# Rescheduling the layer-1 prompt and sample dense stages against the expert-lookup units, with head routing and row transposes moved to match

A Trainium2 kernel in raw Bass, reviewed for correctness before it was run.

## The reference

~~~python
import math
import jax, jax.numpy as jnp
from jax import lax
import numpy as np
D_MODEL = 1024
BATCH = 1
SEQ = 128
DEPTH = 2
DEC_BATCH = 1
DEC_SEQ = 256
PAST_LEN = 128
GRID_W = 64
Q_BLOCK = 128
HD = 64
A_HEADS = 6
A_KV = 2
A_WIDTH = A_HEADS * HD
B_HEADS = 6
B_DK = 32
B_WIDTH = B_HEADS * 2 * B_DK
C_WIDTH = 256
D_MIX = A_WIDTH + B_WIDTH + C_WIDTH
SPLITS = (A_HEADS * HD, A_KV * HD, A_KV * HD,
          B_HEADS * 2 * B_DK, B_HEADS * 2 * B_DK, B_WIDTH,
          C_WIDTH, C_WIDTH, C_WIDTH)
D_PROJ = 640 + 1152 + 768
ROPE_BASE = 10000.0
EPS = 1e-6
P_HEADS = 8
N_KEYS = 128
N_EXPERTS = N_KEYS * N_KEYS
P_QDIM = 256
P_HALF = P_QDIM // 2
P_TOPK = 16
P_CHUNK = 128
kernel_name = "hymba_diffusion_peer_step"
def rms_norm(x, g):
    xf = x.astype(jnp.float32)
    y = xf * lax.rsqrt(jnp.mean(xf * xf, axis=-1, keepdims=True) + EPS)
    return y.astype(x.dtype) * g
def axial_rope_tables(n_tokens, dim):
    n_rows = n_tokens // GRID_W
    row = jnp.broadcast_to(jnp.arange(n_rows)[:, None], (n_rows, GRID_W)).reshape(-1)
    col = jnp.broadcast_to(jnp.arange(GRID_W)[None, :], (n_rows, GRID_W)).reshape(-1)
    quarter = dim // 4
    inv = ROPE_BASE ** (-jnp.arange(quarter, dtype=jnp.float32) / quarter)
    ang_r = row.astype(jnp.float32)[:, None] * inv
    ang_c = col.astype(jnp.float32)[:, None] * inv
    return (jnp.cos(ang_r), jnp.sin(ang_r), jnp.cos(ang_c), jnp.sin(ang_c))
def _rotate(x, cos, sin):
    x1, x2 = jnp.split(x, 2, axis=-1)
    return jnp.concatenate([x1 * cos - x2 * sin, x2 * cos + x1 * sin], axis=-1)
def apply_axial_rope(x, tables):
    cr, sr, cc, sc = tables
    extra = x.ndim - 3
    shp = lambda t: t.reshape(t.shape[:1] + (1,) * extra + t.shape[1:]).astype(x.dtype)
    xr, xc = jnp.split(x, 2, axis=-1)
    return jnp.concatenate([_rotate(xr, shp(cr), shp(sr)), _rotate(xc, shp(cc), shp(sc))], axis=-1)
def gqa_attention(q, k, v):
    b, s, h, d = q.shape
    kv = k.shape[2]
    g = h // kv
    nb = s // Q_BLOCK
    qb = q.reshape(b, nb, Q_BLOCK, kv, g, d).transpose(1, 0, 2, 3, 4, 5)
    scale = d ** -0.5
    def one_block(qblk):
        sc = jnp.einsum('bqkgd,blkd->bkgql', qblk, k).astype(jnp.float32) * scale
        p = jax.nn.softmax(sc, axis=-1).astype(v.dtype)
        return jnp.einsum('bkgql,blkd->bqkgd', p, v)
    o = lax.map(one_block, qb)
    return o.transpose(1, 0, 2, 3, 4, 5).reshape(b, s, h * d)
def diff_attention(q, k, v, lam):
    b, s, h, _, dk = q.shape
    nb = s // Q_BLOCK
    qb = q.reshape(b, nb, Q_BLOCK, h, 2, dk).transpose(1, 0, 2, 3, 4, 5)
    scale = dk ** -0.5
    def one_block(qblk):
        sc = jnp.einsum('bqhjd,blhjd->bhjql', qblk, k).astype(jnp.float32) * scale
        p = jax.nn.softmax(sc, axis=-1)
        a = (p[:, :, 0] - lam * p[:, :, 1]).astype(v.dtype)
        return jnp.einsum('bhql,blhe->bqhe', a, v)
    o = lax.map(one_block, qb)
    return o.transpose(1, 0, 2, 3, 4).reshape(b, s, h, v.shape[-1])
def short_conv_mixer(x_in, b_gate, c_gate, w, bias):
    u = c_gate * x_in
    s = u.shape[1]
    up = jnp.pad(u, ((0, 0), (1, 1), (0, 0)))
    y = up[:, :s] * w[0] + up[:, 1:s + 1] * w[1] + up[:, 2:] * w[2] + bias
    return b_gate * y
def peer_ffn(h, wq, sub_keys, u_tab, v_tab):
    b, s, d = h.shape
    x = h.reshape(-1, P_CHUNK, d)
    def one_chunk(xc):
        q = (xc @ wq).reshape(P_CHUNK, P_HEADS, 2, P_HALF)
        sc = jnp.einsum('thcd,hcnd->thcn', q, sub_keys).astype(jnp.float32)
        s1, i1 = lax.top_k(sc[:, :, 0], P_TOPK)
        s2, i2 = lax.top_k(sc[:, :, 1], P_TOPK)
        cand = (s1[..., :, None] + s2[..., None, :]).reshape(P_CHUNK, P_HEADS, P_TOPK * P_TOPK)
        cand_idx = (i1[..., :, None] * N_KEYS + i2[..., None, :]).reshape(P_CHUNK, P_HEADS, P_TOPK * P_TOPK)
        top_s, pos = lax.top_k(cand, P_TOPK)
        eidx = jnp.take_along_axis(cand_idx, pos, axis=-1)
        gate = jax.nn.softmax(top_s, axis=-1).astype(xc.dtype)
        u = jnp.take(u_tab, eidx, axis=0)
        act = jax.nn.gelu(jnp.einsum('thkd,td->thk', u, xc))
        vv = jnp.take(v_tab, eidx, axis=0)
        return jnp.einsum('thk,thkd->td', gate * act, vv)
    return lax.map(one_chunk, x).reshape(b, s, d)
def modulation(cond, ada_w, ada_b):
    m = jax.nn.silu(cond) @ ada_w + ada_b
    return jnp.split(m[:, None, :], 6, axis=-1)
def split_projection(h, w_in, qn_a, kn_a, qn_b, kn_b):
    b, s, _ = h.shape
    p = h @ w_in
    offsets = np.cumsum(np.array(SPLITS))[:-1].tolist()
    qa, ka, va, qb, kb, vb, ci, cb, cc = jnp.split(p, offsets, axis=-1)
    qa = rms_norm(qa.reshape(b, s, A_HEADS, HD), qn_a)
    ka = rms_norm(ka.reshape(b, s, A_KV, HD), kn_a)
    va = va.reshape(b, s, A_KV, HD)
    qb = rms_norm(qb.reshape(b, s, B_HEADS, 2, B_DK), qn_b)
    kb = rms_norm(kb.reshape(b, s, B_HEADS, 2, B_DK), kn_b)
    vb = vb.reshape(b, s, B_HEADS, 2 * B_DK)
    return qa, ka, va, qb, kb, vb, ci, cb, cc
def merge_mixers(oa, ob, oc, lam_init, subln_g, out_norm_a, out_norm_c, w_out):
    b, s = oa.shape[:2]
    ob = rms_norm(ob, subln_g) * (1.0 - lam_init)
    y = jnp.concatenate([rms_norm(oa, out_norm_a), ob.reshape(b, s, B_WIDTH),
                         rms_norm(oc, out_norm_c)], axis=-1)
    return y @ w_out
def setup_inputs(seed: int = 0) -> dict:
    key = jax.random.key(seed)
    ks = iter(jax.random.split(key, 40))
    nrm = lambda shape, scale=1.0: jax.random.normal(next(ks), shape, jnp.float32) * scale
    gain = lambda shape: 1.0 + 0.02 * jax.random.normal(next(ks), shape, jnp.float32)
    return {
        "x_prompt": nrm((BATCH, SEQ, D_MODEL)),
        "x_sample": nrm((DEC_BATCH, DEC_SEQ, D_MODEL)),
        "cache_a_k": nrm((DEC_BATCH, DEPTH, PAST_LEN, A_KV, HD)),
        "cache_a_v": nrm((DEC_BATCH, DEPTH, PAST_LEN, A_KV, HD)),
        "cache_b_k": nrm((DEC_BATCH, DEPTH, PAST_LEN, B_HEADS, 2, B_DK)),
        "cache_b_v": nrm((DEC_BATCH, DEPTH, PAST_LEN, B_HEADS, 2 * B_DK)),
        "c": nrm((DEC_BATCH, D_MODEL)),
        "c_ctx": nrm((D_MODEL,)),
        "ada_w": nrm((DEPTH, D_MODEL, 6 * D_MODEL), 0.5 * D_MODEL ** -0.5),
        "ada_b": nrm((DEPTH, 6 * D_MODEL), 0.02),
        "norm1_g": gain((DEPTH, D_MODEL)),
        "norm2_g": gain((DEPTH, D_MODEL)),
        "w_in": nrm((DEPTH, D_MODEL, D_PROJ), D_MODEL ** -0.5),
        "qn_a": gain((DEPTH, HD)),
        "kn_a": gain((DEPTH, HD)),
        "qn_b": gain((DEPTH, B_DK)),
        "kn_b": gain((DEPTH, B_DK)),
        "lam_q1": nrm((DEPTH, B_DK), 0.1),
        "lam_k1": nrm((DEPTH, B_DK), 0.1),
        "lam_q2": nrm((DEPTH, B_DK), 0.1),
        "lam_k2": nrm((DEPTH, B_DK), 0.1),
        "subln_g": gain((DEPTH, 2 * B_DK)),
        "out_norm_a": gain((DEPTH, A_WIDTH)),
        "out_norm_c": gain((DEPTH, C_WIDTH)),
        "conv_w": nrm((DEPTH, 3, C_WIDTH), 3 ** -0.5),
        "conv_b": nrm((DEPTH, C_WIDTH), 0.02),
        "w_out": nrm((DEPTH, D_MIX, D_MODEL), D_MIX ** -0.5),
        "peer_wq": nrm((DEPTH, D_MODEL, P_HEADS * P_QDIM), D_MODEL ** -0.5),
        "peer_keys": nrm((DEPTH, P_HEADS, 2, N_KEYS, P_HALF), P_HALF ** -0.5),
        "peer_u": nrm((DEPTH, N_EXPERTS, D_MODEL), D_MODEL ** -0.5),
        "peer_v": nrm((DEPTH, N_EXPERTS, D_MODEL), 1.0),
    }
def reference(x_prompt, x_sample, cache_a_k, cache_a_v, cache_b_k, cache_b_v, c, c_ctx,
              ada_w, ada_b, norm1_g, norm2_g, w_in, qn_a, kn_a, qn_b, kn_b,
              lam_q1, lam_k1, lam_q2, lam_k2, subln_g, out_norm_a, out_norm_c,
              conv_w, conv_b, w_out, peer_wq, peer_keys, peer_u, peer_v):
    n_lat = x_sample.shape[1]
    rope_a = axial_rope_tables(n_lat, HD)
    rope_b = axial_rope_tables(n_lat, B_DK)
    xp = x_prompt
    xs = x_sample
    new_ak, new_av, new_bk, new_bv = [], [], [], []
    for l in range(DEPTH):
        lam_init = 0.8 - 0.6 * math.exp(-0.3 * l)
        lam = (jnp.exp(jnp.sum((lam_q1[l] * lam_k1[l]).astype(jnp.float32)))
               - jnp.exp(jnp.sum((lam_q2[l] * lam_k2[l]).astype(jnp.float32))) + lam_init)
        sh1, sc1, g1, sh2, sc2, g2 = modulation(c_ctx[None, :], ada_w[l], ada_b[l])
        h = rms_norm(xp, norm1_g[l]) * (1.0 + sc1) + sh1
        qa, ka, va, qb, kb, vb, ci, cb, cc = split_projection(h, w_in[l], qn_a[l], kn_a[l], qn_b[l], kn_b[l])
        new_ak.append(ka)
        new_av.append(va)
        new_bk.append(kb)
        new_bv.append(vb)
        oa = gqa_attention(qa, ka, va)
        ob = diff_attention(qb, kb, vb, lam)
        oc = short_conv_mixer(ci, cb, cc, conv_w[l], conv_b[l])
        xp = xp + g1 * merge_mixers(oa, ob, oc, lam_init, subln_g[l], out_norm_a[l], out_norm_c[l], w_out[l])
        h = rms_norm(xp, norm2_g[l]) * (1.0 + sc2) + sh2
        xp = xp + g2 * peer_ffn(h, peer_wq[l], peer_keys[l], peer_u[l], peer_v[l])
        sh1, sc1, g1, sh2, sc2, g2 = modulation(c, ada_w[l], ada_b[l])
        h = rms_norm(xs, norm1_g[l]) * (1.0 + sc1) + sh1
        qa, ka, va, qb, kb, vb, ci, cb, cc = split_projection(h, w_in[l], qn_a[l], kn_a[l], qn_b[l], kn_b[l])
        qa = apply_axial_rope(qa, rope_a)
        ka = apply_axial_rope(ka, rope_a)
        qb = apply_axial_rope(qb, rope_b)
        kb = apply_axial_rope(kb, rope_b)
        ka_all = jnp.concatenate([ka, cache_a_k[:, l]], axis=1)
        va_all = jnp.concatenate([va, cache_a_v[:, l]], axis=1)
        kb_all = jnp.concatenate([kb, cache_b_k[:, l]], axis=1)
        vb_all = jnp.concatenate([vb, cache_b_v[:, l]], axis=1)
        oa = gqa_attention(qa, ka_all, va_all)
        ob = diff_attention(qb, kb_all, vb_all, lam)
        oc = short_conv_mixer(ci, cb, cc, conv_w[l], conv_b[l])
        xs = xs + g1 * merge_mixers(oa, ob, oc, lam_init, subln_g[l], out_norm_a[l], out_norm_c[l], w_out[l])
        h = rms_norm(xs, norm2_g[l]) * (1.0 + sc2) + sh2
        xs = xs + g2 * peer_ffn(h, peer_wq[l], peer_keys[l], peer_u[l], peer_v[l])
    new_a_k = jnp.stack(new_ak, axis=1)
    new_a_v = jnp.stack(new_av, axis=1)
    new_b_k = jnp.stack(new_bk, axis=1)
    new_b_v = jnp.stack(new_bv, axis=1)
    return (xp, xs, new_a_k, new_a_v, new_b_k, new_b_v)
_drawn_inputs = setup_inputs
def setup_inputs(seed=0):
    import zlib
    import numpy as np
    out = dict(_drawn_inputs(seed))
    spreads = {}
    factors = {'qn_a': 4.522,
     'kn_a': 2.785,
     'qn_b': 4.898,
     'lam_q1': 4.209,
     'lam_q2': 4.907,
     'lam_k2': 4.772,
     'subln_g': 3.103,
     'out_norm_a': 3.056,
     'out_norm_c': 3.379,
     'conv_b': 3.322,
     'cache_a_k': 8.0,
     'cache_a_v': 8.0}
    for name, (base, spread) in spreads.items():
        noise = np.random.default_rng([zlib.crc32(name.encode()), seed]).standard_normal(out[name].shape)
        drawn = base * np.exp(spread * noise) if base else spread * noise
        out[name] = __import__('jax').numpy.asarray(drawn.astype(out[name].dtype))
    for name, factor in factors.items():
        out[name] = (out[name] * factor).astype(out[name].dtype)
    return out
~~~

## The kernel before

This version passed the check below.

Parts that the change does not touch are left out, as marked.

~~~python
from contextlib import ExitStack
import numpy as np
import concourse.bass as bass
from concourse import mybir
F32 = mybir.dt.float32
U32 = mybir.dt.uint32
ALU = mybir.AluOpType
ACT = mybir.ActivationFunctionType
AXX = mybir.AxisListType.X
P = 128
DM = 1024
KC = DM // P
DEPTH = 2
T = 3
COND = (1, 0, 0)
P_TILES, S_TILES = (0,), (1, 2)
EPS = 1e-6
HD, DK = 64, 32
A_HEADS, A_KV, B_HEADS, CW = 6, 2, 6, 256
AW, BW = A_HEADS * HD, B_HEADS * HD
QA, KA, VA = 0, AW, AW + A_KV * HD
QB = VA + A_KV * HD
KB, VB = QB + BW, QB + 2 * BW
CI = VB + BW
CB, CC = CI + CW, CI + 2 * CW
DPROJ = CC + CW
GA, GB = (VA - QA) // HD, (VB - QB) // DK
N_KEYS = 128
P_HEADS, TOPK = 8, 16
N_EXPERTS = N_KEYS * N_KEYS
NH = T * P_HEADS
GRID_W, ROPE_BASE = 64, 10000.0
PAST = 128
NB = 512
ADA_CHUNKS = 6 * DM // NB
IN_CHUNKS = DPROJ // NB
OUT_CHUNKS = DM // NB
Q_CHUNKS = P_HEADS * 2 * P // NB
WRING = 2
RING_HOMES = 3
HOMES = WRING + RING_HOMES
HOME_ROWS = KC * NB // DM
UNIT_HEADS = P_HEADS // 2
UNIT = UNIT_HEADS * TOPK
UNITS_ALL = DEPTH * T * 2
RING = 14
LEAD = 14
LAG = 12
QUADS = 4
QROWS = P // QUADS
PER = P // UNIT
PARTS = 4
PART = UNIT // PARTS
SPREAD = PART * QROWS + QROWS
GATE_AT = UNIT - 12
EARLY_ROWS = (1, 5, 7, 11)
ROWS_AT = UNIT - 8
ROWS_HEAD = 2
ROWS_PQ = 9
AHEAD = 2
ROWS = 12
UNITS = A_HEADS + 2 * B_HEADS
HEADS = A_HEADS + B_HEADS
QK_PARTS = 4
QK_CHUNKS = 3
QK_BESIDE = QK_PARTS // (IN_CHUNKS - QK_CHUNKS)
WEIGHTS = {False: dict(norm=9, proj=8, late_proj=4, qk=2.5, keys_t=1.5, tile=6, head=4.2, last=2, out=10, pq=7),
           True: dict(norm=10, proj=9, late_proj=9, qk=3, keys_t=3, tile=8, head=7, last=2, out=9, pq=5)}
def steps(tiles):
    nt = len(tiles)
    kinds = ["norm"] * nt
    kinds += ["proj"] * (QK_CHUNKS * nt)
    kinds += (["late_proj"] + ["qk"] * QK_BESIDE) * ((IN_CHUNKS - QK_CHUNKS) * nt)
    kinds += ["keys_t"] * (1 if tiles == P_TILES else 3)
    kinds += (["tile"] + ["head"] * HEADS + ["last", "tile"]) * nt
    return kinds + ["out"] * (OUT_CHUNKS * nt) + ["norm"] * nt + ["qk"] + ["pq"] * 16
FIRST_PQ = 2 * AHEAD + 1
def split_at(tiles):
    return len(steps(tiles)) - 16 + FIRST_PQ
def after_out(tiles):
    return steps(tiles).index("out") + OUT_CHUNKS * len(tiles)
SPARSE = 2 * QUADS
EARLY, LATE = (0, UNIT // 2), (UNIT // 2, UNIT)
GELU_A = 0.044715
GELU_B = float(np.sqrt(2.0 / np.pi))
NEG = -3.0e38
PARAMS = {}
# ... lines 88 to 93 left out
N_PARAMS = _at
C_ZERO, C_ID, C_IOTA, C_EPS, C_PLUS = 0, P, 3 * P, 3 * P + TOPK, 3 * P + TOPK + 1
C_PICK = C_PLUS + 3
N_CONST = C_PICK + ROWS
COND_AT, COND_COLS = 5, 5 + QROWS
ROPE_W = 2 * HD + 2 * DK
N_DENSE = 2 * ROPE_W
SHIFT1, GAIN1, GATE1, SHIFT2, GAIN2, GATE2 = range(6)
class Steps:
# ... lines 103 to 109 left out
    def before_search(self, ins):
        self.after(ins)
        self.engine.sem_inc(self.search_may, 1)
class Piece:
    def __init__(self, stage, first=0, last=None, weight=None):
        kinds = steps(stage[1])
        weights = WEIGHTS[stage[1] == P_TILES]
        self.stage = stage
        self.weights = [weight or weights[kind] for kind in kinds[first:last]]
class Beside:
    def __init__(self, pieces, programs, items):
# ... lines 121 to 132 left out
    def end(self):
        while self.at < len(self.steps):
            self.step()
class Segment:
    def __init__(self, u, v, beside=None, last=False, rows=(0, UNIT)):
        self.u, self.v, self.beside, self.last = u, v, beside, last
        self.first_row, self.end_row = rows
        self.items = UNIT if u is not None else self.end_row - self.first_row
        self.begins = v is not None and self.first_row == 0
        self.ends = v is not None and self.end_row == UNIT
        self.lag = LAG if u is not None and self.begins else 0
        self.next_u = None
    def rows_added(self, i):
        if self.v is None:
            return None
        if self.u is not None and self.first_row:
            return self.first_row + i // SPARSE * QUADS if i % SPARSE == SPARSE - 1 else None
        return self.first_row + i - self.lag - QUADS + 1 if i % QUADS == QUADS - 1 and i >= self.lag else None
P0, S0, P1, S1 = (0, P_TILES), (0, S_TILES), (1, P_TILES), (1, S_TILES)
def pieces(name):
    if name is None:
        return (), 1
    if name == "start":
        return (Piece(P0, 0, split_at(P_TILES)),), 1
    if name == "s0_first":
        return (Piece(P0, split_at(P_TILES), None, 2.5), Piece(S0, 0, S0_HALF)), UNIT
    if name == "s0_last":
        return (Piece(S0, S0_HALF, after_out(S_TILES)),), UNIT
    if name == "s0_end":
        return (Piece(S0, after_out(S_TILES), split_at(S_TILES)),), UNIT // 2
    if name == "s0_rest":
        return (Piece(S0, split_at(S_TILES)),), REST_ITEMS
    if name == "p1":
        return (Piece(P1),), 3 * UNIT + 20
    if name == "s1_first":
        return (Piece(S1, 0, S1_HALF),), UNIT
    if name == "s1_last":
        return (Piece(S1, S1_HALF, after_out(S_TILES)),), UNIT
    if name == "s1_end":
        return (Piece(S1, after_out(S_TILES), split_at(S_TILES)),), UNIT // 2
    return (Piece(S1, split_at(S_TILES)),), REST_ITEMS
def segments():
    order = (Segment(0, None, "s0_first", True), Segment(1, 0, "s0_last", True),
             Segment(None, 1, "s0_end", True, EARLY), Segment(2, 1, "s0_rest", True, LATE),
            Segment(3, 2, "p1"), Segment(4, 3, "p1"), Segment(5, 4, "p1"), Segment(None, 5, "p1", True),
            Segment(6, None, "s1_first", True), Segment(7, 6, "s1_last", True),
             Segment(None, 7, "s1_end", True, EARLY), Segment(8, 7, "s1_rest", True, LATE),
            Segment(9, 8), Segment(10, 9), Segment(11, 10), Segment(None, 11))
    for g, after in zip(order, order[1:]):
        g.next_u = after.u
    return order
REST_ITEMS = 40
S0_HALF = 23
S1_HALF = 20
def ada(l, first, last):
    return [("ada", l, n) for n in range(first, last)]
def modulation_plan():
    rest = ada(0, 4, ADA_CHUNKS) + ada(1, 0, ADA_CHUNKS)
    kinds = steps(P_TILES)
    heads = kinds.index("head")
    places = [kinds.index("keys_t") - 1] * 2 + list(range(heads, heads + 10)) + [kinds.index("last")]
    prompt, sample = {}, {}
    for at, which in zip(places, rest):
        prompt.setdefault(at, []).append(which)
        if which == ("ada", 0, 9):
            prompt[at].append(("gain", 1))
    keys_t = steps(S_TILES).index("keys_t")
    places = [keys_t - 3] + [keys_t - 2] * 2 + [keys_t - 1] * 2 + [keys_t, keys_t + 1]
    for at, which in zip(places, rest[13:], strict=True):
        sample.setdefault(at, []).append(which)
    sample[places[-1]].append(("gain", 2))
    return {P0: prompt, S0: sample}
FIRST = ada(0, 0, 4) + [("gain", 0)]
PLAN = modulation_plan()
def chunks():
    order = list(FIRST)
    for l in range(DEPTH):
        for tiles in (P_TILES, S_TILES):
            nt, kinds = len(tiles), steps(tiles)
            proj = [at for at, kind in enumerate(kinds) if kind in ("proj", "late_proj")]
# ... lines 213 to 221 left out
CHUNKS = chunks()
CHUNK = {which: c for c, which in enumerate(CHUNKS)}
FIRST_OUT, FIRST_Q = CHUNK["out", 0, P_TILES, 0], CHUNK["q", 0, P_TILES, 0]
# ... lines 225 to 233 left out
HOME, LATEST = homes()
ADA_ORDER = {which: n for n, which in enumerate(c for c in CHUNKS if c[0] == "ada")}
SAMPLES = [l * T + t for l in range(DEPTH) for t in S_TILES]
HOLD_BEFORE = {2 * tau: tau for tau in SAMPLES}
# ... lines 238 to 257 left out
LOOKUPS = lookups()
PLACE = {which: n for n, which in enumerate(LOOKUPS)}
def stage_programs(modulate, dense_stages):
    def program(stage):
        for at, _ in enumerate(dense_stages(*stage)):
            for which in PLAN.get(stage, {}).get(at, ()):
                modulate(which)
            yield
    return {stage: program(stage) for stage in (P0, S0, P1, S1)}
def start_beside(name, programs):
    some, items = pieces(name)
# ... lines 269 to 271 left out
def build(nc, x_prompt, x_sample, cache_a_k, cache_a_v, cache_b_k, cache_b_v, cond, ada_w, ada_b, norm_g,
          w_in, params, w_out, peer_wq, peer_keys, peer_u, peer_v, const, dense_const,
          y_prompt, y_sample, new_a_k, new_a_v, new_b_k, new_b_v):
    with ExitStack() as ctx:
        def sb(name, shape, dt=F32):
            return ctx.enter_context(nc.sbuf_tensor(name, shape, dt))
        def psum(name):
            return ctx.enter_context(nc.psum_tensor(name, [P, 2 * NB], F32))
        def sem(name):
            return ctx.enter_context(nc.semaphore(name))
# ... lines 282 to 284 left out
        zeros = consts[:, C_ZERO:C_ZERO + P]
        iota16 = consts[:, C_IOTA:C_IOTA + TOPK]
        eps = consts[:, C_EPS:C_EPS + 1]
        condT = sb("condT", [P, KC, COND_COLS])
# ... lines 289 to 298 left out
        proj = proj_buf[:].rearrange("p (t n) -> p t n", t=2)
        keysT = proj_buf[:, 0:2 * P_HEADS * P].rearrange("p (i n) -> p i n", n=P)
        pqT = proj_buf[:, 2 * P_HEADS * P:2 * P_HEADS * P + 4 * 2 * P].rearrange("p (r n) -> p r n", r=4)
        scores_buf = sb("scores", [P, NH * 2 * N_KEYS])
        peer_scores = scores_buf[:].rearrange("p (n m) -> p n m", m=2 * N_KEYS)
        h2 = sb("h2", [P, T, DM])
        h2_flat = h2[:].rearrange("p t d -> p (t d)")
        class Work:
            def __init__(self, tiles):
                n, first = len(tiles), tiles[0]
                self.slots = slots = 1 if n == 1 else 3
                self.at = first * P_HEADS * 2 * N_KEYS
                self.h_at = first * DM
                self.probs = self.take(5 * slots * P).rearrange("p (r n) -> p r n", r=5)
# ... lines 313 to 325 left out
                self.kT = kT.rearrange("p (c j n) -> p c j n", c=4, j=slots)
                assert self.at <= (first + n) * P_HEADS * 2 * N_KEYS and self.h_at <= (first + n) * DM
            def take(self, n):
                self.at += n
# ... lines 330 to 336 left out
        def home(c):
# ... lines 338 to 341 left out
            return rows.rearrange("p (k n) -> p k n", k=KC)
        work_of = {P_TILES: Work(P_TILES), S_TILES: Work(S_TILES)}
        sumsq = sb("sumsq", [P, 4])
        rstd = sb("rstd", [P, 4])
# ... lines 346 to 354 left out
        cond_work = sb("cond_work", [P, 2, KC, 2])
        hit = sb("hit", [P, 2, TOPK, TOPK])
        cand = hit[:, 0]
        st_rest = hit[:, 1].rearrange("p a b -> p (a b)")
        half_top = sb("half_top", [P, 2, TOPK])
        half_idx = sb("half_idx", [P, 2, TOPK], U32)
        pair_top = sb("pair_top", [P, 2, P_HEADS, TOPK])
        pair_pos = sb("pair_pos", [P, TOPK], U32)
        pair_ab = sb("pair_ab", [P, 2, TOPK], U32)
        pair_key = sb("pair_key", [P, 2, TOPK])
        picks = sb("picks", [P, 4, PER, UNIT_HEADS, TOPK])
        u_rows = sb("u_rows", [P, 2, TOPK], U32)
        v_rows = sb("v_rows", [P, 2, UNIT], U32)
        gate_sum = sb("gate_sum", [P, UNIT_HEADS])
# ... lines 369 to 393 left out
        def rows_at(unit):
            if unit not in EARLY_ROWS:
                return ps_acc[:, P:2 * P]
            return ps_mm[:, 0:P] if unit == UNITS_ALL - 1 else ps_mb[:, NB:NB + P]
        def early_row(l, tiles):
            unit = l * 2 * T + 1
            return unit if tiles == S_TILES and unit in EARLY_ROWS else None
        def conv_up(l, tiles):
            return ps_mb[:, CW:2 * CW] if tight(l, tiles) else ps_mb[:, NB:NB + CW]
# ... lines 403 to 492 left out
        def nth(l, tiles, per, i):
            return (l * T + tiles[0]) * per + i + 1
        def group_nth(l, tiles, i=0, per=1):
            return (l * 2 + (tiles == S_TILES)) * per + i + 1
        def held(tau):
# ... lines 498 to 522 left out
        def _(sp):
# ... lines 524 to 558 left out
            def layer_constants(l):
                if l:
                    sp.wait_ge(ps_done, group_nth(l - 1, S_TILES, 15, 16))
                sp.dma_start(par[:], params[l:l + 1, :].partition_broadcast(P).rearrange("p o n -> p (o n)")).then_inc(params_loaded, 16)
                sp.dma_start(dense[:], dense_const).then_inc(params_loaded, 16)
# ... lines 564 to 587 left out
        def _(pool):
# ... lines 589 to 598 left out
            def take_unit(unit):
                pool.wait_ge(rows_ready, unit + 1)
                pool.sem_inc(gather_may, 1)
                pool.tensor_scalar(v_rows[:, unit % 2, :], turned_rows[:], base(unit // 2), None, ALU.add).then_inc(rows_taken, 1)
# ... lines 603 to 617 left out
            for place, (table, n) in enumerate(LOOKUPS):
                if table == "u":
                    if n % TOPK == 0:
                        take_head(n // TOPK)
                    src, rows = peer_u, u_rows[:, n // TOPK % 2, n % TOPK:n % TOPK + 1]
                else:
                    if n % UNIT == 0:
# ... lines 625 to 631 left out
        def _(pe):
# ... lines 633 to 639 left out
            def broadcast(out, l, t, part, n0=0, n=2):
# ... lines 641 to 644 left out
                for i in range(n):
                    last = pe.matmul(out[:, i * NB:(i + 1) * NB], pick, mods[:, l, (n0 + i) * NB:(n0 + i + 1) * NB],
                                     start=True, stop=True)
                return last
            def modulate(which):
# ... lines 650 to 680 left out
            def dense_stages(l, tiles):
                w_, nt = work_of[tiles], len(tiles)
                nk = w_.slots
                if l or tiles == S_TILES:
                    pe.wait_ge(ps_ready, group_nth(l, tiles, -1, 16))
                if l and tiles == S_TILES:
                    pe.wait_ge(u_used, l * 2 * T * UNIT)
                yield from norm(l, tiles, 0)
                pe.wait_ge(hT_ready, nth(l, tiles, 2, nt - 1))
                for n in range(IN_CHUNKS):
                    w = arrived("in", l, tiles, n)
                    for j in range(nt):
# ... lines 693 to 700 left out
                        if n >= QK_CHUNKS:
                            for _ in range(QK_BESIDE):
                                yield "qk"
                pe.wait_ge(qk_ready, group_nth(l, tiles))
                if tiles == S_TILES:
                    pe.wait_ge(past_loaded, (l + 1) * 64)
                for j in range(nk):
# ... lines 708 to 717 left out
                for j, t in enumerate(tiles):
                    if j:
                        pe.wait_ge(merged_ready, nth(l, tiles, 1, j - 1))
                    down, up = shift(1), shift(-1)
                    pe.matmul(ps_mb[:, 0:CW], down, w_.conv_u[:, j, :], start=True, stop=(t != 2))
                    if t == 2:
                        pe.matmul(ps_mb[:, 0:CW], shift(1 - P), w_.conv_u[:, 0, :], start=False, stop=True)
                    last = pe.matmul(conv_up(l, tiles), up, w_.conv_u[:, j, :], start=True, stop=(t != 1))
                    if t == 1:
                        last = pe.matmul(conv_up(l, tiles), shift(P - 1), w_.conv_u[:, 1, :],
                                         start=False, stop=True)
                    last.then_inc(conv_mm, 1)
                    if j:
# ... lines 731 to 736 left out
                    def scores(head):
                        for u in units(head):
# ... lines 739 to 744 left out
                            k = w_.kT[lo:lo + n, c, :, :].rearrange("p j n -> p (j n)")
                            pe.matmul(scores_at(l, tiles, g, nk * P), q, k, start=True, stop=True, tile_position=(lo, 0)).then_inc(score_mm, 1)
                    def transpose_probs(head):
                        u = units(head)[0]
# ... lines 749 to 757 left out
                    def weigh_values(head):
# ... lines 759 to 761 left out
                        if head == A_HEADS and j == nt - 1 and early_row(l, tiles) is not None:
                            pe.wait_ge(rows_ready, early_row(l, tiles) + 1)
                        for s in range(nk):
                            if head < A_HEADS:
# ... lines 766 to 776 left out
                    for head in range(HEADS):
# ... lines 778 to 785 left out
                        if early_row(l, tiles) is not None and j == nt - 1 and head == ROWS_HEAD:
                            turn_rows(early_row(l, tiles))
                        yield "head"
                    transpose_probs(HEADS - 1)
# ... lines 790 to 794 left out
                    for k in range(KC):
                        last = pe.transpose(transposed(l, tiles)[:, k * P:(k + 1) * P], merged[:, k * P:(k + 1) * P], ident)
                    last.then_inc(mergedT_mm, 1)
                    yield "tile"
                pe.wait_ge(mergedT_ready, nth(l, tiles, 1, nt - 1))
                for n in range(OUT_CHUNKS):
                    w = arrived("out", l, tiles, n)
                    for j, t in enumerate(tiles):
                        i = n * nt + j
                        if i >= 2:
                            pe.wait_ge(x_mixed, nth(l, tiles, OUT_CHUNKS, i - 2))
                        for k in range(KC):
                            pe.matmul(mm(i), hT[:, k, j * P:(j + 1) * P], w[:, k, :], start=(k == 0), stop=(k == KC - 1))
                        broadcast(ps_mb[:, (i % 2) * NB:(i % 2 + 1) * NB], l, t, GATE1, n0=n, n=1).then_inc(out_mm, 1)
                        yield "out"
                pe.wait_ge(x_mixed, nth(l, tiles, OUT_CHUNKS, OUT_CHUNKS * nt - 1))
                yield from norm(l, tiles, 1)
                pe.wait_ge(hT_ready, nth(l, tiles, 2, 2 * nt - 1))
                pe.wait_ge(keys_ready, group_nth(l, tiles))
                yield "qk"
                def half_scores(i):
                    pe.wait_ge(pq_ready, group_nth(l, tiles, i, 16))
                    if i >= 2:
                        pe.wait_ge(ps_ready, group_nth(l, tiles, i - 2, 16))
                    if (l, tiles) == P1 and i == ROWS_PQ:
                        pe.wait_ge(rows_ready, 2 * T)
                    for j in range(nt):
                        last = pe.matmul(key_scores_at(l, tiles, i, nt * P)[:, j * P:(j + 1) * P], pqT[:, i % 4, j * P:(j + 1) * P], keysT[:, i, :],
                                         start=True, stop=True)
                    last.then_inc(ps_done, 1)
                for i in range(16):
                    if i % 4 == 0:
                        w = arrived("q", l, tiles, i // 4)
                    if i >= 2:
                        pe.wait_ge(pq_ready, group_nth(l, tiles, i - 2, 16))
                    for k in range(KC):
                        last = pe.matmul(mm(i, nt * P), w[:, k, (i % 4) * P:(i % 4 + 1) * P], hT[:, k, 0:nt * P],
                                         start=(k == 0), stop=(k == KC - 1))
                    last.then_inc(pq_mm, 1)
                    if i:
                        half_scores(i - 1)
                    if (l, tiles) == P1 and i == ROWS_PQ:
                        pe.wait_ge(ps_ready, group_nth(l, tiles, i - 2, 16))
                        turn_rows(2 * T - 1)
                    if i == 15:
                        half_scores(15)
                    yield "pq"
            def turn_rows(unit):
                pe.wait_ge(picks_ready, (unit + 1) * UNIT_HEADS)
                chosen = picks[:, unit % 4].rearrange("p z h k -> p (z h k)")
                pe.transpose(rows_at(unit), chosen, ident).then_inc(rows_mm, 1)
            def turn(unit):
                tau, half = unit // 2, unit % 2
                made["turned"] += 1
                pe.wait_ge(mod_added, DEPTH * ADA_CHUNKS)
                pe.wait_ge(coef_ready, unit + 1)
                if half:
                    pe.wait_ge(acc_copied, tau + 1)
                elif tau:
                    pe.wait_ge(x_fed, tau)
                pe.transpose(ps_acc[:, 0:P], coef[:].rearrange("p z k -> p (z k)"), ident).then_inc(turned_mm, 1)
                if unit not in EARLY_ROWS:
                    turn_rows(unit)
            def add_rows(unit, i):
                if i == 0:
                    pe.wait_ge(rows_ready, unit + 1)
                if i % PART == 0:
                    pe.wait_ge(cols_ready, unit * PARTS + i // PART + 1)
# ... lines 863 to 881 left out
            for g in segments():
                if g.beside != of:
                    of = g.beside
                    side = start_beside(of, programs)
                if g.begins:
                    turn(g.v)
                for i in range(g.items):
                    side.item()
                    if g.u == UNITS_ALL - 1 and i == ROWS_AT:
                        pe.wait_ge(pq_ready, group_nth(*S1, 15, 16))
                        turn_rows(g.u)
                    r = g.rows_added(i)
                    if r is not None:
# ... lines 895 to 902 left out
        def _(act):
# ... lines 904 to 906 left out
            def modulate(which):
                pass
            def norm(l, tiles, stage):
                for j, t in enumerate(tiles):
# ... lines 911 to 918 left out
            def dense_stages(l, tiles):
# ... lines 920 to 923 left out
                if l:
                    for t in tiles:
                        act.wait_ge(x_fed, (l - 1) * T + t + 1)
                if l or tiles == S_TILES:
                    act.wait_ge(ps_ready, group_nth(l, tiles, -1, 16))
                yield from norm(l, tiles, 0)
                def qk_roots():
                    for j in range(nt - 1):
                        yield
                    act.wait_ge(qk_meansq, group_nth(l, tiles))
                    act.activation(qk_root[:, 0:nt], qk_ms[:, 0:nt], ACT.Sqrt).then_inc(qk_rooted, 1)
                    if tiles == P_TILES:
# ... lines 936 to 959 left out
                for j in range(nt):
# ... lines 961 to 979 left out
                    for head in range(HEADS):
# ... lines 981 to 984 left out
                        if early_row(l, tiles) is not None and j == nt - 1 and head == ROWS_HEAD:
                            copy_rows(early_row(l, tiles))
                        yield "head"
                    copy_probsT(HEADS - 1)
# ... lines 989 to 999 left out
                    act.activation(merged[:, (i % 2) * NB:(i % 2 + 1) * NB], mm(i), ACT.Copy).then_inc(out_copied, 1)
                    yield "out"
                act.wait_ge(x_mixed, nth(l, tiles, OUT_CHUNKS, OUT_CHUNKS * nt - 1))
                yield from norm(l, tiles, 1)
                if tiles == P_TILES:
                    act.wait_ge(kv_stored, (l + 1) * 64)
                c = CHUNK["keys", l, tiles]
                act.wait_ge(*filled(c))
                act.activation(keysT.rearrange("p i n -> p (i n)"),
                               home(c).rearrange("p k n -> p (k n)")[:, 0:2 * P_HEADS * P],
                               ACT.Copy).then_inc(keys_ready, 1)
                yield "qk"
                def copy_scores(i):
                    act.wait_ge(ps_done, group_nth(l, tiles, i, 16))
                    h, c = i // 2, i % 2
                    to = peer_scores.rearrange("p (t h) m -> p t h m", t=T)[:, tiles[0]:tiles[0] + nt, h, c * N_KEYS:(c + 1) * N_KEYS]
                    act.activation(to, key_scores_at(l, tiles, i, nt * P).rearrange("p (t n) -> p t n", t=nt), ACT.Copy).then_inc(ps_ready, 1)
                for i in range(16):
                    act.wait_ge(pq_mm, group_nth(l, tiles, i, 16))
                    if i >= 4:
                        act.wait_ge(ps_done, group_nth(l, tiles, i - 4, 16))
                    act.activation(pqT[:, i % 4, 0:nt * P], mm(i, nt * P), ACT.Copy).then_inc(pq_ready, 1)
                    if i:
                        copy_scores(i - 1)
                    if (l, tiles) == P1 and i == ROWS_PQ:
                        copy_rows(2 * T - 1)
                    if i == 15:
                        copy_scores(i)
                    yield "pq"
            def gate_exps(unit):
                act.wait_ge(gate_diff, unit + 1)
                act.activation(gates_of(unit), poly[:], ACT.Exp).then_inc(gate_exp, 1)
            def gelu_tanh(unit):
                act.wait_ge(poly_ready, unit + 1)
                act.activation(poly[:], poly[:], ACT.Tanh, scale=GELU_B).then_inc(tanh_ready, 1)
            def copy_rows(unit):
                act.wait_ge(rows_mm, unit + 1)
                if unit:
                    act.wait_ge(rows_taken, unit)
                for j in range(PER):
                    rows = slice(j * UNIT, (j + 1) * UNIT)
                    last = act.activation(turned_rows[rows, :], rows_at(unit)[rows, j:P:PER], ACT.Copy)
                last.then_inc(rows_ready, 1)
            def copy_turned(unit):
                if unit not in EARLY_ROWS:
                    copy_rows(unit)
                act.wait_ge(turned_mm, unit + 1)
                if unit:
                    act.wait_ge(cols_ready, unit * PARTS)
                act.activation(turned[:], ps_acc[:, 0:P], ACT.Copy).then_inc(turned_ready, 1)
# ... lines 1050 to 1066 left out
            def hold_rows(tau):
                act.wait_ge(u_used, 2 * tau * UNIT)
                act.wait_ge(h_ready, nth(tau // T, S_TILES, 2, 2 * len(S_TILES) - 1))
                act.activation(ps_tr[:], h2[:, tau % T, :], ACT.Copy).then_inc(h_held, 1)
            def copy_sum(unit):
# ... lines 1072 to 1079 left out
            for g in segments():
                if g.beside != of:
                    of = g.beside
                    side = start_beside(of, programs)
                if g.begins:
# ... lines 1085 to 1089 left out
                for i in range(g.items):
# ... lines 1091 to 1093 left out
                    if g.u == UNITS_ALL - 1 and i == ROWS_AT:
                        copy_rows(g.u)
                    if g.begins and i in (PART + 1 + g.lag, 2 * PART + 1 + g.lag):
                        spread(g.v, (i - g.lag) // PART + 1)
# ... lines 1098 to 1109 left out
        def _(dve):
# ... lines 1111 to 1135 left out
            def norm(l, tiles, stage):
                nt = len(tiles)
                dve.wait_ge(rms_root, group_nth(l, tiles, stage, 2))
                step.after(dve.reciprocal(rstd[:, 0:nt], rstd[:, 0:nt]))
                for j, t in enumerate(tiles):
# ... lines 1141 to 1151 left out
            def dense_stages(l, tiles):
# ... lines 1153 to 1166 left out
                def queries_and_keys():
# ... lines 1168 to 1177 left out
                    yield
                    dve.wait_ge(qk_rooted, group_nth(l, tiles))
                    step.after(dve.reciprocal(qk_root[:, 0:nt], qk_root[:, 0:nt]))
                    for j, t in enumerate(tiles):
# ... lines 1182 to 1229 left out
                for j, t in enumerate(tiles):
                    def maxima(head):
                        for u in units(head):
                            dve.wait_ge(score_mm, nth(l, tiles, UNITS, j * UNITS + u))
                            dve.tensor_reduce(negmax[:, u:u + 1], scores_at(l, tiles, j * UNITS + u, nk * P), AXX, ALU.max,
                                              negate=True).then_inc(negmax_ready, 1)
                    def mix(head):
                        u = units(head)[0]
# ... lines 1238 to 1309 left out
                for i in range(16):
                    yield "pq"
            def route(n):
                tau, h = n // P_HEADS, n % P_HEADS
                p = tau % 2
                scores = peer_scores[:, tau % T * P_HEADS + h, :]
                top = pair_top[:, p, h, :]
                tiles = S_TILES if tau % T else P_TILES
                dve.wait_ge(ps_ready, group_nth(tau // T, tiles, 2 * h + 1, 16))
                dve.sem_inc(search_may, 1)
                for lo, src in ((0, scores), (8, st_rest)):
# ... lines 1321 to 1344 left out
                dve.tensor_scalar(pair_ab[:, 0], pair_pos[:], 4, None, ALU.logical_shift_right)
                step.after(dve.tensor_scalar(pair_ab[:, 1], pair_pos[:], TOPK - 1, None, ALU.bitwise_and))
                step.after(dve.tensor_tensor(hit[:], iota16.unsqueeze(1).unsqueeze(1).broadcast_to(hit.shape),
                                             pair_ab[:].unsqueeze(3).broadcast_to(hit.shape), ALU.is_equal))
# ... lines 1349 to 1352 left out
                to = picks[:, n // UNIT_HEADS % 4, :, h % UNIT_HEADS, :]
                key = pair_key[:].unsqueeze(2).broadcast_to([P, 2, PER, TOPK])
                dve.scalar_tensor_tensor(out=to, in0=key[:, 0], scalar=float(N_KEYS), in1=key[:, 1],
                                         op0=ALU.mult, op1=ALU.add).then_inc(picks_ready, 1)
            def gate_diffs(unit):
                top = gates_of(unit).rearrange("p (h k) -> p h k", k=TOPK)
                dve.tensor_tensor(poly[:].rearrange("p (h k) -> p h k", k=TOPK), top, top[:, :, 0:1].broadcast_to(top.shape),
                                  ALU.subtract).then_inc(gate_diff, 1)
            def gates(unit):
                top = gates_of(unit).rearrange("p (h k) -> p h k", k=TOPK)
                dve.wait_ge(gate_exp, unit + 1)
                step.after(dve.tensor_reduce(gate_sum[:], top, AXX, ALU.add))
# ... lines 1365 to 1397 left out
                step.after(dve.tensor_tensor(h2[:, t, :], h2[:, t, :], ps_acc[:], ALU.mult))
                dve.tensor_tensor(x[:, t, :], x[:, t, :], h2[:, t, :], ALU.add).then_inc(x_fed, 1)
            for which in FIRST:
                modulate(which)
            programs = stage_programs(modulate, dense_stages)
            start_beside("start", programs).end()
            side, of = start_beside(None, programs), None
            routed, routing = 0, iter(())
            for g in segments():
                if g.beside != of:
                    of = g.beside
                    side = start_beside(of, programs)
                for i in range(g.items):
                    if g.u is not None and i == 0:
                        for _ in routing:
                            pass
                        while routed < g.u * UNIT_HEADS + AHEAD:
                            for _ in route(routed):
                                pass
                            routed += 1
                    if g.u is None:
                        side.item()
                        continue
                    head = g.u * UNIT_HEADS + i // TOPK + AHEAD
                    if i % TOPK == TOPK // 2 and head == routed and (head % P_HEADS or head // P_HEADS % T == 2):
                        for _ in routing:
                            pass
                        routing = route(routed)
                        routed += 1
                    next(routing, None)
                    if i == GATE_AT:
                        gate_diffs(g.u)
                    if i == GATE_AT + 4:
                        gates(g.u)
                    dot(g.u * UNIT + i)
                    side.item()
                if g.u is not None:
                    coefficients(g.u)
                if g.last:
                    side.end()
                    if g.beside == "p1":
                        for _ in range(P_HEADS):
                            for _ in route(routed):
                                pass
                            routed += 1
                if g.ends and g.v % 2:
                    feed(g.v // 2)
def rope_tables():
    tokens = np.arange(2 * P)
    parts = []
    for dim in (HD, DK):
        quarter = dim // 4
        inv = np.float32(ROPE_BASE) ** (-np.arange(quarter, dtype=np.float32) / np.float32(quarter))
        cos, sin = [], []
        for pos in (tokens // GRID_W, tokens % GRID_W):
            angle = pos.astype(np.float32)[:, None] * inv
            cos += [np.cos(angle)] * 2
            sin += [-np.sin(angle), np.sin(angle)]
        parts += [np.concatenate(cos, 1), np.concatenate(sin, 1)]
    return np.concatenate(parts, 1).astype(np.float32)
def shape_constants():
    const = np.zeros((P, N_CONST), np.float32)
    const[:, C_ID:C_ID + P] = np.eye(P)
    const[:, C_IOTA:C_IOTA + TOPK] = np.arange(TOPK)
    const[:, C_EPS] = EPS
    for r in range(ROWS):
        const[r, C_PLUS] = r % 6 == GAIN1
        const[r, C_PLUS + 1] = r % 6 == GAIN2
        const[r, C_PLUS + 2] = r % 6 in (GAIN1, GAIN2)
# ... lines 1467 to 1476 left out
def kernel(**inputs):
# ... lines 1478 to 1488 left out
    arrays["ada_b"] = np.tile(a["ada_b"].reshape(DEPTH, 6, DM), (1, 2, 1))
# ... lines 1490 to 1506 left out
    aps = {n: nc.dram_tensor(n, v.shape, mybir.dt.from_np(v.dtype), kind="ExternalInput").ap() for n, v in arrays.items()}
    aps |= {n: nc.dram_tensor(n, s, F32, kind="ExternalOutput").ap() for n, s in outs.items()}
# ... lines 1509 to 1512 left out
~~~

## The change

The change removes two segments in which the lookup pipeline ran only half full: one that added V rows of unit 5 with no U dots, and one that did U dots of unit 6 with no V adds. The layer-1 prompt stage is packed into 164 items beside units 3, 4 and 5. Unit 6 can then pair with unit 5, and the first sample stages of layer 1 run entirely beside unit 7. Routing of layer-1 prompt heads joins the ordinary two-heads-ahead flow, and unit 5 goes back to the ordinary row transpose in `turn`.

~~~diff
--- before.py
+++ after.py
@@ -52,12 +52,11 @@
 PARTS = 4
 PART = UNIT // PARTS
 SPREAD = PART * QROWS + QROWS
 GATE_AT = UNIT - 12
-EARLY_ROWS = (1, 5, 7, 11)
+EARLY_ROWS = (1, 7, 11)
 ROWS_AT = UNIT - 8
 ROWS_HEAD = 2
-ROWS_PQ = 9
 AHEAD = 2
 ROWS = 12
 UNITS = A_HEADS + 2 * B_HEADS
 HEADS = A_HEADS + B_HEADS
@@ -162,29 +161,25 @@
         return (Piece(S0, after_out(S_TILES), split_at(S_TILES)),), UNIT // 2
     if name == "s0_rest":
         return (Piece(S0, split_at(S_TILES)),), REST_ITEMS
     if name == "p1":
-        return (Piece(P1),), 3 * UNIT + 20
-    if name == "s1_first":
-        return (Piece(S1, 0, S1_HALF),), UNIT
+        return (Piece(P1),), 2 * UNIT + 36
     if name == "s1_last":
-        return (Piece(S1, S1_HALF, after_out(S_TILES)),), UNIT
+        return (Piece(S1, 0, after_out(S_TILES)),), UNIT
     if name == "s1_end":
         return (Piece(S1, after_out(S_TILES), split_at(S_TILES)),), UNIT // 2
     return (Piece(S1, split_at(S_TILES)),), REST_ITEMS
 def segments():
     order = (Segment(0, None, "s0_first", True), Segment(1, 0, "s0_last", True),
              Segment(None, 1, "s0_end", True, EARLY), Segment(2, 1, "s0_rest", True, LATE),
-            Segment(3, 2, "p1"), Segment(4, 3, "p1"), Segment(5, 4, "p1"), Segment(None, 5, "p1", True),
-            Segment(6, None, "s1_first", True), Segment(7, 6, "s1_last", True),
-             Segment(None, 7, "s1_end", True, EARLY), Segment(8, 7, "s1_rest", True, LATE),
+             Segment(3, 2, "p1"), Segment(4, 3, "p1"), Segment(5, 4, "p1", True), Segment(6, 5),
+             Segment(7, 6, "s1_last", True), Segment(None, 7, "s1_end", True, EARLY), Segment(8, 7, "s1_rest", True, LATE),
             Segment(9, 8), Segment(10, 9), Segment(11, 10), Segment(None, 11))
     for g, after in zip(order, order[1:]):
         g.next_u = after.u
     return order
 REST_ITEMS = 40
 S0_HALF = 23
-S1_HALF = 20
 def ada(l, first, last):
     return [("ada", l, n) for n in range(first, last)]
 def modulation_plan():
     rest = ada(0, 4, ADA_CHUNKS) + ada(1, 0, ADA_CHUNKS)
@@ -815,10 +810,8 @@
                 def half_scores(i):
                     pe.wait_ge(pq_ready, group_nth(l, tiles, i, 16))
                     if i >= 2:
                         pe.wait_ge(ps_ready, group_nth(l, tiles, i - 2, 16))
-                    if (l, tiles) == P1 and i == ROWS_PQ:
-                        pe.wait_ge(rows_ready, 2 * T)
                     for j in range(nt):
                         last = pe.matmul(key_scores_at(l, tiles, i, nt * P)[:, j * P:(j + 1) * P], pqT[:, i % 4, j * P:(j + 1) * P], keysT[:, i, :],
                                          start=True, stop=True)
                     last.then_inc(ps_done, 1)
@@ -832,11 +825,8 @@
                                          start=(k == 0), stop=(k == KC - 1))
                     last.then_inc(pq_mm, 1)
                     if i:
                         half_scores(i - 1)
-                    if (l, tiles) == P1 and i == ROWS_PQ:
-                        pe.wait_ge(ps_ready, group_nth(l, tiles, i - 2, 16))
-                        turn_rows(2 * T - 1)
                     if i == 15:
                         half_scores(15)
                     yield "pq"
             def turn_rows(unit):
@@ -1020,10 +1010,8 @@
                         act.wait_ge(ps_done, group_nth(l, tiles, i - 4, 16))
                     act.activation(pqT[:, i % 4, 0:nt * P], mm(i, nt * P), ACT.Copy).then_inc(pq_ready, 1)
                     if i:
                         copy_scores(i - 1)
-                    if (l, tiles) == P1 and i == ROWS_PQ:
-                        copy_rows(2 * T - 1)
                     if i == 15:
                         copy_scores(i)
                     yield "pq"
             def gate_exps(unit):
@@ -1418,9 +1406,9 @@
                     if g.u is None:
                         side.item()
                         continue
                     head = g.u * UNIT_HEADS + i // TOPK + AHEAD
-                    if i % TOPK == TOPK // 2 and head == routed and (head % P_HEADS or head // P_HEADS % T == 2):
+                    if i % TOPK == TOPK // 2 and head == routed and (head % P_HEADS or head // P_HEADS % T != 1):
                         for _ in routing:
                             pass
                         routing = route(routed)
                         routed += 1
@@ -1434,13 +1422,8 @@
                 if g.u is not None:
                     coefficients(g.u)
                 if g.last:
                     side.end()
-                    if g.beside == "p1":
-                        for _ in range(P_HEADS):
-                            for _ in route(routed):
-                                pass
-                            routed += 1
                 if g.ends and g.v % 2:
                     feed(g.v // 2)
 def rope_tables():
     tokens = np.arange(2 * P)
~~~

## The check

The check is the build for the chip, then a run in the instruction-level simulator with its race detector on. The run must end, and the outputs must be finite and agree with the reference within bounds. The ways it can end:

A. it passes
B. a data race: two accesses to the same memory (SBUF, PSUM or DRAM) that nothing orders, a PSUM bank conflict among them
C. a semaphore race: a wait that different increments can meet, or an increment or clear that is not ordered with a wait and can change what the wait sees
D. deadlock or hang: instructions wait on each other for ever, whether the build finds the cycle, the simulator stops, or the run times out
E. NaN or inf turns up in an output or on the way
F. wrong values: finite, but they differ from the reference by more than the check allows
G. a read of memory that was never written or still holds another tile's data, or an access out of bounds
H. the build refuses the kernel: no space, an operand or instruction that the hardware rules do not allow, or a check of the builder such as low-precision accumulation
I. the chip stops the program with an error

## The review, before the run

**Routing counts (DVE).** In segment (5,4), `head = g.u * UNIT_HEADS + i // TOPK + AHEAD` gives 22, 23, 24, 25 at i = 8, 24, 40, 56.
- The new test `!= 1` admits head 24 (tau 3, tile 0).
- The "p1" piece has `2 * UNIT + 36` = 164 items, so its last step falls by i = 35 of this segment. `route(24)` waits for `ps_ready` 34, whose producers precede it on PE and ACT.
- Segment 6 starts with `routed` = 26 and takes heads 26–29. Segment 7 takes 30 and 31.
- Head 32 is tau 4, with 4 % 3 = 1, so it is still refused until segment 8. No head is lost or doubled by removing the eight-head loop.

**Unit 5 rows.** With 5 out of `EARLY_ROWS`, both `rows_at(5)` and `copy_turned(5)` use `ps_acc[:, P:2 * P]`, as unit 3 does.
- `turn(5)` waits `acc_copied` 3, which orders it after the unit-4 sum.
- `copy_rows` waits `rows_mm` before either ACT read, so PE and ACT do not meet in that bank.
- The deleted waits in `half_scores` and in the pq loop guarded only the old `ps_mb` placement. Rows are still turned in the order 5, 6, 7, so the `rows_mm` and `rows_taken` thresholds hold.

**Doubtful place 1: `turn_rows(7)` inside S1.** It waits for `picks_ready` 32, and all heads used to be routed before S1 began.
- `route(31)` now starts at item 24 of segment (7,6), beside S1 steps 0–56.
- The S1 weight up to `after_out` is 275.3 over 64 items, about 4.3 per item. Head 2 of the last tile ends at weight 189.5, near item 44.
- Layer 0 has the same shape in a tighter form. "s0_last" weighs 168.8 and its head 2 ends near item 31, while `route(7)` also starts at item 24. That passed, so the new margin is wider. DVE reaches the end of the route before it needs any score that PE issues after `turn_rows(7)`.

**Doubtful place 2: early S1 steps beside V adds.** Steps 0–19 formerly ran with `v` None.
- `ps_acc` is now live during norm and projection. Stage-1 norm already ran beside unit 7 in "s1_end", and P1 projected beside V adds.
- Only modulation appears to be guarded against `ps_acc`, through `mod_added` in `turn`. S1 has no entry in `PLAN`.

**Doubtful place 3: lost implied ordering.** P1's end used to follow `turn(5)` on PE, hence every unit-5 dot and every tau-2 route. It no longer does.
- PE at S1 waits explicitly for `u_used` 384, which frees `ps_tr`.
- ACT waits for `x_fed` 3, and the DVE norm waits on ACT's root.
- The SP load of past keys and values is not shown. It should carry its own wait, and it deserves the least trust.

**Buffer reuse.**
- `picks` has four slots. `route(24)` overwrites unit 2, which was turned at the start of (3,2); DVE has since waited on later PE results of P1.
- `pair_top` has tau parity. Tau 3 overwrites tau 1, consumed by the end of (3,2).
- Tau-3 dots read `h2[:, 0]`. S1 works in tiles 1 and 2, bounded by the assert in `Work`. `feed(2)` ends segment (6,5) before S1 starts.

**Ring and accumulation.** Segment (6,5) has the same lag of 12 as (4,3), and `turn(6)` waits `x_fed` 3. The spreads at items 29 and 45 follow the adds at 27 and 43 that free their columns. Table bases are chosen per tau, so layer-0 V rows and layer-1 U rows can mix.

**Steps.** The S1 pieces run 0 to `after_out`, then to `split_at`, then to the end, with no gap. The empty side for (6,5) already occurs for (9,8).

**Shapes and numerics.** Arithmetic, shapes and dtypes are unchanged.

Chances: A 79, B 6, C 1, D 8, E 1, F 2, G 1, H 1, I 1.

Forecast: A

## The result

The version deadlocked.

~~~text
DeadlockException: Deadlock detected!
simulate(): machine quiescent with 6 timeline(s) still parked — deadlock:
  core 0 I-11853: parked on SemWait { wait: SyncWait { sync_type: semaphore, id: 173, ant_name: Some("row_full11"), wait_mode: sem_ge_imm, wait_value: Some(1632), wait_reg: None }, receive_overhead_ns: 12 }
  core 0 I-13488: parked on SemWait { wait: SyncWait { sync_type: semaphore, id: 159, ant_name: Some("gate_diff"), wait_mode: sem_ge_imm, wait_value: Some(12), wait_reg: None }, receive_overhead_ns: 8 }
  core 0 I-13490: parked on DeviceAcquire { device: Engine { engine: Activation, component: WAIT_STAGE }, role: OTHER, parts: DeviceParts { mask: 65535, mode: 0 } }
  core 0 I-18516: parked on SemWait { wait: SyncWait { sync_type: semaphore, id: 156, ant_name: Some("ps_ready"), wait_mode: sem_ge_imm, wait_value: Some(66), wait_reg: None }, receive_overhead_ns: 11 }
  core 0 I-232: parked on SemWait { wait: SyncWait { sync_type: semaphore, id: 191, ant_name: Some("x_fed"), wait_mode: sem_ge_imm, wait_value: Some(6), wait_reg: None }, receive_overhead_ns: 0 }
  core 0 I-6629: parked on SemWait { wait: SyncWait { sync_type: semaphore, id: 176, ant_name: Some("u_used"), wait_mode: sem_ge_imm, wait_value: Some(745), wait_reg: None }, receive_overhead_ns: 8 }
  Core 0: DVE is stuck at I-18516 (EventSemaphore, just before kernel.py:1310): ps_ready (Sem156) is 64 and must be >= 66. Everything found on this core that adds to it has run; ACT I-13408 (Activation, kernel.py:1006) is the last in program order.
  Core 0: PL is stuck at I-6629 (EventSemaphore, just before kernel.py:624): u_used (Sem176) is 744 and must be >= 745. DVE I-19481 (ISA, kernel.py:1364) would add 1, but comes 5 instructions after I-18516, where DVE is stuck; 23 more instructions would add to it.
  Core 0: ACT is stuck at I-13488 (Activation, kernel.py:1019): gate_diff (Sem159) is 11 and must be >= 12. DVE I-18585 (TensorTensor, kernel.py:1347) would add 1, but comes 57 instructions after I-18516, where DVE is stuck.
  Core 0: SP is stuck at I-232 (DMACopy, kernel.py:579): x_fed (Sem191) is 5 and must be >= 6. DVE I-18680 (TensorTensor, kernel.py:1387) would add 1, but comes 128 instructions after I-18516, where DVE is stuck.
  Core 0: PE is stuck at I-11853 (EventSemaphore, just before kernel.py:860): row_full11 (Sem173) is 1616 and must be >= 1632. PL I-6635 (DMACopy, kernel.py:624) would add 16, but comes 4 instructions after I-6629, where PL is stuck; 7 more instructions would add to it.
~~~

## The repair

A later version passed the same check. Against the failing version:

~~~diff
--- before.py
+++ after.py
@@ -1401,19 +1401,19 @@
                             pass
                         while routed < g.u * UNIT_HEADS + AHEAD:
                             for _ in route(routed):
                                 pass
                             routed += 1
                     if g.u is None:
                         side.item()
                         continue
                     head = g.u * UNIT_HEADS + i // TOPK + AHEAD
-                    if i % TOPK == TOPK // 2 and head == routed and (head % P_HEADS or head // P_HEADS % T != 1):
+                    if i % TOPK == TOPK // 2 and head == routed and (head % P_HEADS or head // P_HEADS in (2, 3, 5)):
                         for _ in routing:
                             pass
                         routing = route(routed)
                         routed += 1
                     next(routing, None)
                     if i == GATE_AT:
                         gate_diffs(g.u)
                     if i == GATE_AT + 4:
                         gates(g.u)
~~~

## Why

**Cause.** The fault is the changed condition in the DVE loop, `head // P_HEADS % T != 1`. It admits a head that does not exist.

The kernel has DEPTH · T · P_HEADS = 2 · 3 · 8 = 48 heads, numbered 0 to 47. The first half of the condition, `head % P_HEADS`, is zero only at multiples of 8, so the second half decides for heads 8, 16, 24, 32, 40 and 48, which are tau 1 to 6. Modulo 3 these give 1, 2, 0, 1, 2, 0.
- The old `== 2` admitted tau 2 and 5.
- The new `!= 1` admits tau 2, 3, 5 and also tau 6. Tau 3 was the addition wanted once the eight-head loop after "p1" was gone; without it the `while routed` loop would route heads 24 and 25 at the start of unit 6. Tau 6 lies past the end.

**Order of events.** In the last U segment, `Segment(11, 10)`, `head = g.u * UNIT_HEADS + i // TOPK + AHEAD` is 44 + i // 16 + 2.
- Items 8 and 24 start heads 46 and 47, which leaves `routed` at 48.
- At item 40, head is 48, equal to `routed`. Tau is 6 and 6 % 3 is 0, so the test passes and `routing = route(routed)` starts `route(48)`.
- `next(routing, None)` then emits its wait. There tau // T is 2, the tile set is `P_TILES` and h is 0, so `group_nth` gives (2 · 2 + 0) · 16 + 1 + 1 = 66.

`ps_ready` is incremented 16 times in each of four dense stages, 64 in all. The tool says "ps_ready (Sem156) is 64 and must be >= 66" and "Everything found on this core that adds to it has run". This is therefore a wait on an increment that does not exist, not a circular wait.

**The other engines.** In DVE code order, the stuck wait comes before `dot(g.u * UNIT + i)` of the same item. Forty dots of unit 11 are done, so `u_used` is 11 · 64 + 40 = 744, the value printed, and the Pool engine waits for 745. PE waits for row data that a later Pool gather would deliver. `gate_diffs` comes at item 52, later in DVE order, so `gate_diff` stays at 11 and ACT waits for 12. The last `feed` is later still, so SP waits for `x_fed` 6. All of them are downstream of DVE, and by the tool's message none of them has an instruction left that would release DVE.

**Why nothing else objected.** The indices of head 48 wrap: `tau % T` and `% 4` keep its accesses inside existing buffers, so no bounds error appears in the lines shown. Under the old test head 48 was refused. Head 49 was then never equal to `routed`.

**Repair.** `head // P_HEADS in (2, 3, 5)` is the same set without 6. It still admits tau 3, which the new schedule uses, and still refuses 1 and 4, which the `while routed` loop handles at the start of units 2 and 8. Head 48 is never started, so the wait for 66 is never issued. That is a cure, since the wait should not exist. The one changed line is the whole repair. The new segments, the 164-item "p1" piece, the smaller `EARLY_ROWS` and the removed waits remain in the version that passed, so they had no part in the failure.

**Not settled.** What `route(48)` would have overwritten had it got past its wait was not run.

## On a chip

It would hang on a chip too: by the code, nothing ever raises `ps_ready` above 64, and the Trainium skill's "Debugging Trainium Hangs" lists unsatisfiable semaphore waits among the causes of a hang. A run on a chip is not run here.

## The review in hindsight

The review looked at the right line and stopped too early. It wrote "The new test `!= 1` admits head 24 (tau 3, tile 0)." It then closed the subject with "Head 32 is tau 4, with 4 % 3 = 1, so it is still refused until segment 8. No head is lost or doubled by removing the eight-head loop."

It did not carry the sum on to segments 9 to 11, whose `Segment` entries are unchanged. The condition is shared by every unit, however. Continuing the same sum to g.u = 11 gives heads 46, 47, 48 and 49. At 48, `routed` is also 48 and 6 % 3 is 0, so `route(48)` waits for `ps_ready` 66 against a total of 64. All of this was in printed lines.

Most of the review's effort went to orderings around the layer-1 stages. The place it trusted least, the load of past keys and values, was not the fault: the repaired version passed without a change there. No ordering it checked for units 5 to 7 failed in that run.

## What to carry to other kernels

When a guard in a shared loop is widened, evaluate it for every value the loop can produce, the look-ahead past the last item included. A test by remainder can exclude the index one past the end by accident, and a wider test can let that index in. For each wait whose threshold is computed from a loop index, compare the largest threshold with the total that the program adds to that semaphore.
